# Start of the layer-0 input slab: early modulation rows, and the first normalisation done tile by tile

A Trainium2 kernel in Tile, reviewed for correctness before it was run.

## The reference

~~~python
import math
import jax, jax.numpy as jnp
from jax import lax
import numpy as np
D_MODEL = 2048
BATCH = 1
SEQ = 256
DEPTH = 2
EPS = 1e-5
RWKV_HEAD = 64
RWKV_HEADS = D_MODEL // 2 // RWKV_HEAD
RWKV_DIM = RWKV_HEADS * RWKV_HEAD
DECAY_LORA = 64
ICLR_LORA = 64
GATE_LORA = 128
RWKV_LN_EPS = 64e-5
RWKV_PROJ = 3 * RWKV_DIM + DECAY_LORA + ICLR_LORA + GATE_LORA
RWKV_SPLITS = [RWKV_DIM, 2 * RWKV_DIM, 3 * RWKV_DIM, 3 * RWKV_DIM + DECAY_LORA,
               3 * RWKV_DIM + DECAY_LORA + ICLR_LORA]
GDN_HEAD = 128
GDN_HEADS = D_MODEL // 2 // GDN_HEAD
GDN_DIM = GDN_HEADS * GDN_HEAD
GDN_CONV = 4
GDN_CHUNK = 64
GDN_PROJ = 4 * GDN_DIM + 2 * GDN_HEADS
MIX_DIM = RWKV_DIM + GDN_DIM
PROJ_EVEN = RWKV_PROJ + GDN_PROJ
SSM_DINNER = 2 * D_MODEL
SSM_HEAD = 64
SSM_HEADS = SSM_DINNER // SSM_HEAD
SSM_GROUPS = 8
SSM_STATE = 128
SSM_CONV = 4
SSM_CHUNK = 128
SSM_CONV_DIM = SSM_DINNER + 2 * SSM_GROUPS * SSM_STATE
SSM_PROJ = SSM_DINNER + SSM_CONV_DIM + SSM_HEADS
FFN_HIDDEN = ((8 * D_MODEL + 767) // 768) * 256
kernel_name = "hybrid_rwkv7_gdn_mamba2_adaln"
def rms_norm(x, eps=EPS):
    xf = x.astype(jnp.float32)
    return (xf * lax.rsqrt(jnp.mean(xf * xf, -1, keepdims=True) + eps)).astype(x.dtype)
def l2_normalize(x, eps=1e-6):
    return x * lax.rsqrt(jnp.sum(x * x, -1, keepdims=True) + eps)
def ada_modulation(c, w, b):
    mod = (jax.nn.silu(c) @ w + b)[:, None, :]
    shift, scale, gate = jnp.split(mod, 3, axis=-1)
    return shift, scale, gate
def token_shift(p):
    return jnp.pad(p, ((0, 0), (1, 0), (0, 0)))[:, :-1]
def causal_conv1d(x, w, b=None):
    K, C = w.shape
    y = lax.conv_general_dilated(x, w.astype(x.dtype)[:, None, :], window_strides=(1,),
                                 padding=[(K - 1, 0)], dimension_numbers=('NWC', 'WIO', 'NWC'),
                                 feature_group_count=C)
    return y if b is None else y + b
def rwkv7_mix(p, mu, w0, w2, a0, a2, g2, k_k, k_a, r_k, ln_w, ln_b):
    p = p.astype(jnp.float32)
    B, T, _ = p.shape
    p = p + mu * (token_shift(p) - p)
    r, k, v, pw, pa, pg = jnp.split(p, RWKV_SPLITS, axis=-1)
    w = -jax.nn.softplus(-(w0 + jnp.tanh(pw) @ w2)) - 0.5
    a = jax.nn.sigmoid(a0 + pa @ a2)
    g = jax.nn.sigmoid(pg) @ g2
    heads = lambda t: t.reshape(B, T, RWKV_HEADS, RWKV_HEAD)
    kk = l2_normalize(heads(k * k_k), 1e-24)
    k = k * (1.0 + (a - 1.0) * k_a)
    r, k, v, a = heads(r), heads(k), heads(v), heads(a)
    decay = jnp.exp(-jnp.exp(heads(w)))
    b = kk * a
    def step(S, inp):
        r_t, d_t, k_t, v_t, kk_t, b_t = inp
        sa = jnp.einsum('bhvk,bhk->bhv', S, kk_t)
        S = S * d_t[:, :, None, :] - sa[..., None] * b_t[:, :, None, :] + v_t[..., None] * k_t[:, :, None, :]
        return S, jnp.einsum('bhvk,bhk->bhv', S, r_t)
    S0 = jnp.zeros((B, RWKV_HEADS, RWKV_HEAD, RWKV_HEAD), jnp.float32)
    xs = tuple(jnp.moveaxis(t, 1, 0) for t in (r, decay, k, v, kk, b))
    _, y = lax.scan(step, S0, xs)
    y = jnp.moveaxis(y, 0, 1)
    mean = jnp.mean(y, -1, keepdims=True)
    var = jnp.mean(jnp.square(y - mean), -1, keepdims=True)
    y = ((y - mean) * lax.rsqrt(var + RWKV_LN_EPS)).reshape(B, T, RWKV_DIM) * ln_w + ln_b
    y = y + (jnp.sum(r * k * r_k, -1, keepdims=True) * v).reshape(B, T, RWKV_DIM)
    return y * g
def chunk_gated_delta_rule(q, k, v, g, beta):
    B, T, H, Dk = q.shape
    Dv = v.shape[-1]
    C = GDN_CHUNK
    N = T // C
    def chunks(t):
        t = jnp.moveaxis(t, 2, 1)
        return t.reshape(B, H, N, C, *t.shape[3:])
    q, k, v, g, beta = map(chunks, (q, k, v, g, beta))
    gc = jnp.cumsum(g, axis=-1)
    causal = jnp.tril(jnp.ones((C, C), bool))
    strict = jnp.tril(jnp.ones((C, C), bool), -1)
    decay = jnp.exp(jnp.where(causal, gc[..., :, None] - gc[..., None, :], -jnp.inf))
    kb = k * beta[..., None]
    a_mat = jnp.where(strict, jnp.einsum('bhnck,bhnsk->bhncs', kb, k) * decay, 0.0)
    eye = jnp.eye(C, dtype=a_mat.dtype)
    rhs = jnp.concatenate([v * beta[..., None], kb * jnp.exp(gc)[..., None]], -1)
    sol = lax.linalg.triangular_solve(a_mat + eye, rhs, left_side=True, lower=True, unit_diagonal=True)
    u, w = sol[..., :Dv], sol[..., Dv:]
    qk = jnp.einsum('bhnck,bhnsk->bhncs', q, k) * decay
    qg = q * jnp.exp(gc)[..., None]
    g_last = gc[..., -1]
    kd = k * jnp.exp(g_last[..., None] - gc)[..., None]
    def step(S, inp):
        u_c, w_c, qk_c, qg_c, kd_c, gl_c = inp
        v_new = u_c - jnp.einsum('bhck,bhkv->bhcv', w_c, S)
        o_c = jnp.einsum('bhck,bhkv->bhcv', qg_c, S) + jnp.einsum('bhcs,bhsv->bhcv', qk_c, v_new)
        S = S * jnp.exp(gl_c)[..., None, None] + jnp.einsum('bhck,bhcv->bhkv', kd_c, v_new)
        return S, o_c
    xs = tuple(jnp.moveaxis(t, 2, 0) for t in (u, w, qk, qg, kd, g_last))
    S0 = jnp.zeros((B, H, Dk, Dv), jnp.float32)
    _, o = lax.scan(step, S0, xs)
    o = jnp.moveaxis(o, 0, 2).reshape(B, H, T, Dv)
    return jnp.moveaxis(o, 1, 2)
def gated_deltanet_mix(p, conv_w, a_log, dt_bias, norm_w):
    p = p.astype(jnp.float32)
    B, T, _ = p.shape
    qkv, z, pb, pa = jnp.split(p, [3 * GDN_DIM, 4 * GDN_DIM, 4 * GDN_DIM + GDN_HEADS], axis=-1)
    qkv = jax.nn.silu(causal_conv1d(qkv, conv_w))
    q, k, v = [t.reshape(B, T, GDN_HEADS, GDN_HEAD) for t in jnp.split(qkv, 3, axis=-1)]
    q = l2_normalize(q) * GDN_HEAD ** -0.5
    k = l2_normalize(k)
    beta = jax.nn.sigmoid(pb)
    g = -jnp.exp(a_log) * jax.nn.softplus(pa + dt_bias)
    o = chunk_gated_delta_rule(q, k, v, g, beta)
    o = rms_norm(o) * norm_w * jax.nn.silu(z.reshape(B, T, GDN_HEADS, GDN_HEAD))
    return o.reshape(B, T, GDN_DIM)
def ssd_chunked_scan(x, dt, A, bm, cm):
    B, T, H, P = x.shape
    G, S = bm.shape[2], bm.shape[3]
    Hg = H // G
    C = SSM_CHUNK
    N = T // C
    xdt = (x * dt[..., None]).reshape(B, N, C, G, Hg, P)
    a = (dt * A).reshape(B, N, C, G, Hg)
    bm = bm.reshape(B, N, C, G, S)
    cm = cm.reshape(B, N, C, G, S)
    causal = jnp.tril(jnp.ones((C, C), bool))[:, :, None, None]
    def step(state, inp):
        x_c, a_c, b_c, c_c = inp
        acum = jnp.cumsum(a_c, axis=1)
        L = jnp.exp(jnp.where(causal, acum[:, :, None] - acum[:, None, :], -jnp.inf))
        cb = jnp.einsum('blgn,bsgn->blsg', c_c, b_c)
        y = jnp.einsum('blsg,blsgh,bsghp->blghp', cb, L, x_c)
        y = y + jnp.einsum('blgn,bghpn->blghp', c_c, state) * jnp.exp(acum)[..., None]
        a_last = acum[:, -1]
        w_s = jnp.exp(a_last[:, None] - acum)
        state = state * jnp.exp(a_last)[..., None, None] + jnp.einsum('bsgn,bsgh,bsghp->bghpn', b_c, w_s, x_c)
        return state, y
    xs = tuple(jnp.moveaxis(t, 1, 0) for t in (xdt, a, bm, cm))
    state0 = jnp.zeros((B, G, Hg, P, S), jnp.float32)
    _, y = lax.scan(step, state0, xs)
    return jnp.moveaxis(y, 0, 1).reshape(B, T, H, P)
def mamba2_mix(h, w_in, conv_w, conv_b, dt_bias, a_log, d_skip, norm_w, w_out):
    B, T, _ = h.shape
    zxbcdt = (h @ w_in).astype(jnp.float32)
    z, xbc, dt = jnp.split(zxbcdt, [SSM_DINNER, SSM_DINNER + SSM_CONV_DIM], axis=-1)
    xbc = jax.nn.silu(causal_conv1d(xbc, conv_w, conv_b))
    xs, bm, cm = jnp.split(xbc, [SSM_DINNER, SSM_DINNER + SSM_GROUPS * SSM_STATE], axis=-1)
    xs = xs.reshape(B, T, SSM_HEADS, SSM_HEAD)
    bm = bm.reshape(B, T, SSM_GROUPS, SSM_STATE)
    cm = cm.reshape(B, T, SSM_GROUPS, SSM_STATE)
    dt = jax.nn.softplus(dt + dt_bias)
    y = ssd_chunked_scan(xs, dt, -jnp.exp(a_log), bm, cm)
    y = y + xs * d_skip[:, None]
    y = (y.reshape(B, T, SSM_DINNER) * jax.nn.silu(z)).reshape(B, T, SSM_GROUPS, SSM_DINNER // SSM_GROUPS)
    y = rms_norm(y).reshape(B, T, SSM_DINNER) * norm_w
    return y.astype(h.dtype) @ w_out
def swiglu(h, w1, w3, w2):
    return (jax.nn.silu(h @ w1) * (h @ w3)) @ w2
def setup_inputs(seed: int = 0) -> dict:
    key = jax.random.key(seed)
    ks = iter(jax.random.split(key, 64))
    nrm = lambda shape, s: jax.random.normal(next(ks), shape, jnp.float32) * s
    uni = lambda shape, lo, hi: jax.random.uniform(next(ks), shape, jnp.float32, lo, hi)
    NE = (DEPTH + 1) // 2
    NO = DEPTH // 2
    def dt_bias(shape):
        dt = jnp.exp(uni(shape, math.log(1e-3), math.log(1e-1)))
        return dt + jnp.log(-jnp.expm1(-dt))
    return {
        "x": nrm((BATCH, SEQ, D_MODEL), 1.0),
        "c": nrm((BATCH, D_MODEL), 1.0),
        "ada_mix_w": nrm((DEPTH, D_MODEL, 3 * D_MODEL), 0.5 * D_MODEL ** -0.5),
        "ada_mix_b": nrm((DEPTH, 3 * D_MODEL), 0.02),
        "ada_ffn_w": nrm((DEPTH, D_MODEL, 3 * D_MODEL), 0.5 * D_MODEL ** -0.5),
        "ada_ffn_b": nrm((DEPTH, 3 * D_MODEL), 0.02),
        "hg_w_in": nrm((NE, D_MODEL, PROJ_EVEN), D_MODEL ** -0.5),
        "hg_w_out": nrm((NE, MIX_DIM, D_MODEL), MIX_DIM ** -0.5),
        "rwkv_mu": uni((NE, RWKV_PROJ), 0.0, 1.0),
        "rwkv_w0": uni((NE, RWKV_DIM), -6.0, -0.5),
        "rwkv_w2": nrm((NE, DECAY_LORA, RWKV_DIM), 0.5 * DECAY_LORA ** -0.5),
        "rwkv_a0": nrm((NE, RWKV_DIM), 0.1),
        "rwkv_a2": nrm((NE, ICLR_LORA, RWKV_DIM), ICLR_LORA ** -0.5),
        "rwkv_g2": nrm((NE, GATE_LORA, RWKV_DIM), GATE_LORA ** -0.5),
        "rwkv_k_k": 0.85 + nrm((NE, RWKV_DIM), 0.02),
        "rwkv_k_a": 1.0 + nrm((NE, RWKV_DIM), 0.02),
        "rwkv_r_k": nrm((NE, RWKV_HEADS, RWKV_HEAD), 0.1),
        "rwkv_ln_w": 1.0 + nrm((NE, RWKV_DIM), 0.02),
        "rwkv_ln_b": nrm((NE, RWKV_DIM), 0.02),
        "gdn_conv_w": nrm((NE, GDN_CONV, 3 * GDN_DIM), GDN_CONV ** -0.5),
        "gdn_a_log": jnp.log(uni((NE, GDN_HEADS), 1.0, 16.0)),
        "gdn_dt_bias": dt_bias((NE, GDN_HEADS)),
        "gdn_norm_w": 1.0 + nrm((NE, GDN_HEAD), 0.02),
        "ssm_w_in": nrm((NO, D_MODEL, SSM_PROJ), D_MODEL ** -0.5),
        "ssm_conv_w": nrm((NO, SSM_CONV, SSM_CONV_DIM), SSM_CONV ** -0.5),
        "ssm_conv_b": nrm((NO, SSM_CONV_DIM), 0.02),
        "ssm_dt_bias": dt_bias((NO, SSM_HEADS)),
        "ssm_a_log": jnp.log(uni((NO, SSM_HEADS), 1.0, 16.0)),
        "ssm_d": 1.0 + nrm((NO, SSM_HEADS), 0.02),
        "ssm_norm_w": 1.0 + nrm((NO, SSM_DINNER), 0.02),
        "ssm_w_out": nrm((NO, SSM_DINNER, D_MODEL), SSM_DINNER ** -0.5),
        "ffn_w1": nrm((DEPTH, D_MODEL, FFN_HIDDEN), D_MODEL ** -0.5),
        "ffn_w3": nrm((DEPTH, D_MODEL, FFN_HIDDEN), D_MODEL ** -0.5),
        "ffn_w2": nrm((DEPTH, FFN_HIDDEN, D_MODEL), FFN_HIDDEN ** -0.5),
        "final_norm_w": 1.0 + nrm((D_MODEL,), 0.02),
    }
def reference(x, c, ada_mix_w, ada_mix_b, ada_ffn_w, ada_ffn_b, hg_w_in, hg_w_out,
              rwkv_mu, rwkv_w0, rwkv_w2, rwkv_a0, rwkv_a2, rwkv_g2, rwkv_k_k, rwkv_k_a,
              rwkv_r_k, rwkv_ln_w, rwkv_ln_b, gdn_conv_w, gdn_a_log, gdn_dt_bias, gdn_norm_w,
              ssm_w_in, ssm_conv_w, ssm_conv_b, ssm_dt_bias, ssm_a_log, ssm_d, ssm_norm_w,
              ssm_w_out, ffn_w1, ffn_w3, ffn_w2, final_norm_w):
    for i in range(DEPTH):
        j = i // 2
        shift, scale, gate = ada_modulation(c, ada_mix_w[i], ada_mix_b[i])
        h = rms_norm(x) * (1.0 + scale) + shift
        if i % 2 == 0:
            p = h @ hg_w_in[j]
            y_a = rwkv7_mix(p[..., :RWKV_PROJ], rwkv_mu[j], rwkv_w0[j], rwkv_w2[j], rwkv_a0[j],
                            rwkv_a2[j], rwkv_g2[j], rwkv_k_k[j], rwkv_k_a[j], rwkv_r_k[j],
                            rwkv_ln_w[j], rwkv_ln_b[j])
            y_b = gated_deltanet_mix(p[..., RWKV_PROJ:], gdn_conv_w[j], gdn_a_log[j],
                                     gdn_dt_bias[j], gdn_norm_w[j])
            y = jnp.concatenate([y_a, y_b], axis=-1).astype(x.dtype) @ hg_w_out[j]
        else:
            y = mamba2_mix(h, ssm_w_in[j], ssm_conv_w[j], ssm_conv_b[j], ssm_dt_bias[j],
                           ssm_a_log[j], ssm_d[j], ssm_norm_w[j], ssm_w_out[j])
        x = x + gate * y
        shift, scale, gate = ada_modulation(c, ada_ffn_w[i], ada_ffn_b[i])
        h = rms_norm(x) * (1.0 + scale) + shift
        x = x + gate * swiglu(h, ffn_w1[i], ffn_w3[i], ffn_w2[i])
    return rms_norm(x) * final_norm_w
_first_inputs = setup_inputs
def setup_inputs(seed=0):
    import zlib
    import numpy as np
    out = dict(_first_inputs(seed))
    spreads = {}
    factors = {'rwkv_w2': 8.0,
     'rwkv_a0': 8.0,
     'rwkv_k_k': 8.0,
     'rwkv_k_a': 8.0,
     'rwkv_ln_w': 8.0,
     'rwkv_ln_b': 8.0,
     'gdn_a_log': 4.443,
     'gdn_norm_w': 8.0,
     'ssm_conv_b': 7.712,
     'ssm_d': 8.0,
     'ssm_norm_w': 8.0,
     'final_norm_w': 2.873}
    for name, (base, spread) in spreads.items():
        noise = np.random.default_rng([zlib.crc32(name.encode()), seed]).standard_normal(out[name].shape)
        drawn = base * np.exp(spread * noise) if base else spread * noise
        out[name] = __import__('jax').numpy.asarray(drawn.astype(out[name].dtype))
    for name, factor in factors.items():
        out[name] = (out[name] * factor).astype(out[name].dtype)
    return out
_narrow_inputs = setup_inputs
def setup_inputs(seed=0):
    out = dict(_narrow_inputs(seed))
    wider = {'ada_ffn_b': 4.32,
     'rwkv_k_k': 6.2,
     'rwkv_ln_w': 4.14,
     'rwkv_ln_b': 3.93,
     'gdn_a_log': 12.0,
     'gdn_dt_bias': 10.46,
     'gdn_norm_w': 5.87,
     'ssm_d': 4.22,
     'ssm_norm_w': 3.84,
     'final_norm_w': 3.3}
    for name, times in wider.items():
        mean = out[name].mean()
        out[name] = (mean + times * (out[name] - mean)).astype(out[name].dtype)
    return out
_drawn_inputs = setup_inputs
def setup_inputs(seed=0):
    import zlib
    import numpy as np
    out = dict(_drawn_inputs(seed))
    spreads = {}
    factors = {}
    for name, (base, spread) in spreads.items():
        noise = np.random.default_rng([zlib.crc32(name.encode()), seed]).standard_normal(out[name].shape)
        drawn = base * np.exp(spread * noise) if base else spread * noise
        out[name] = __import__('jax').numpy.asarray(drawn.astype(out[name].dtype))
    for name, factor in factors.items():
        out[name] = (out[name] * factor).astype(out[name].dtype)
    return out
~~~

## The kernel before

This version passed the check below.

Parts that the change does not touch are left out, as marked.

~~~python
import math
from contextlib import ExitStack
import numpy as np
import concourse.bass as bass
import concourse.tile as tile
from concourse import mybir
from concourse._compat import with_exitstack
F32 = mybir.dt.float32
F32R = mybir.dt.float32r
AF = mybir.ActivationFunctionType
ALU = mybir.AluOpType
AX = mybir.AxisListType
PSUM = bass.MemoryType.PSUM
DRAM = bass.MemoryType.DRAM
P = 128
T = 256
KT = 16
NH = 44
NHH = 22
EPS = 1e-5
KAPPA = -0.5 * math.exp(-0.5)
_COLS = [
# ... lines 23 to 26 left out
COL = {}
# ... lines 28 to 31 left out
NPRM = _n
_ROWS = [("gal", 8), ("gdt", 8), ("sal", 64), ("sdt", 64)]
ROW = {}
# ... lines 35 to 38 left out
NROW = _n
_CST = [("ident", 128), ("tri", 128), ("gmask", 256), ("lvl8", 64), ("lvl16", 64), ("blk2", 64), ("ones", 64)]
CST = {}
# ... lines 42 to 45 left out
NCST = _n
ORDER0 = [(q[0], int(q[1:])) for q in "r0 r1 z0 g0 r2 r3 g1 r4 z1 r5 g2 r6 r7 g3 z2 z3".split()]
LATENCY = 4.0
_AT = {q: i + (0.5 if q[0] == "z" else LATENCY) for i, q in enumerate(k + str(j) for k, j in ORDER0)}
YORDER0 = sorted(range(KT), key=lambda q: _AT[f"r{q}"] if q < 8 else max(_AT[f"g{q // 2 - 4}"], _AT[f"z{q // 2 - 4}"]))
CUTS = [0, 9, 12, 16]
FIRST0 = "gates v0 la lg r0 k0 r1 k1 v1 V0 Q0 K0 z0 z1".split()
def _names0():
    out = list(FIRST0)
    for k, j in ORDER0:
# ... lines 56 to 59 left out
        else:
            q = [f"z{2 * j}", f"z{2 * j + 1}"]
        out += [z for z in q if z not in out]
    return out
NAMES0 = _names0()
KE = 14
KM = 8
SLAB0, SLAB1, SLABF = len(FIRST0), 7, 8
STEP = 1
LAG = 4
SOON = 1000.0
INI = 6
RAW = 5
PIECE = 8
LEAD = 2
PARTS = 3
WORK0 = 6
WORK1 = 10
IDLE = 500.0
ADAS = 2
FILL = -500.0
LATE = 2000.0
DUE = 1.0
QUEUE = 0.0
EARLY = 48
PADS = 3
BURST = (3,)
SPARE = 3
FLIGHT = 4
INVERSES = 4
AHEAD = -600.0
BACKLOG = 4000.0
# ... lines 92 to 140 left out
def prepare(i):
# ... lines 142 to 155 left out
    ], 1)
    d["rows"] = np.concatenate([
        i["gdn_a_log"][0], i["gdn_dt_bias"][0], i["ssm_a_log"][0], i["ssm_dt_bias"][0]])[None, :]
    d["cst"] = _constants()
# ... lines 160 to 209 left out
class Clock:
# ... lines 211 to 231 left out
    def keys(self, x):
        b = getattr(x, "bass_ap", None)
        if b is None:
            return []
        q = b.tensor
        name = self.alias.get(q.name, q.name)
        ap = list(b.ap)
        if not name.startswith(("h", "y", "x", "t", "g", "R", "M")) or len(ap) < 2:
            return [name]
        f = 1
        for k in list(q.shape)[1:]:
            f *= k
        o = b.offset % f
        e = o + sum((k - 1) * st for st, k in ap[1:])
        return [(name, z) for z in range(o // 256, e // 256 + 1)]
    def cost(self, i, name):
# ... lines 248 to 260 left out
        if e == t.DVE:
            ps = any(getattr(getattr(x, "bass_ap", None), "tensor", None) is not None
                     and x.bass_ap.tensor.name.startswith("bank") for x in list(i.outs) + list(i.ins))
            if name in ("tensor_scalar", "tensor_copy") and not ps:
                return 65.0 + 0.53 * n
            return (130.0 if name == "scalar_tensor_tensor" else 70.0) + 1.05 * n
# ... lines 267 to 271 left out
    def issue(self, i, name):
# ... lines 273 to 275 left out
        for x in i.ins:
            for k in self.keys(x):
                w = self.wr.get(k)
                if w is not None:
                    t = max(t, w[0] + self.lag(w[1], e))
        for x in i.outs:
            for k in self.keys(x):
                for d in (self.wr, self.rd):
                    w = d.get(k)
                    if w is not None:
                        t = max(t, w[0] + self.lag(w[1], e))
        if dma:
# ... lines 288 to 302 left out
class Ordered:
# ... lines 304 to 306 left out
    def __getattr__(self, name):
        f = getattr(self._eng, name)
        def call(*a, **k):
            n = len(self._tc.nc.cur_bb.bb.instructions)
            r = f(*a, **k)
            for i in self._tc.nc.cur_bb.bb.instructions[n:]:
                p = self._last.get(i.engine)
                if p is not None:
                    self._tc.add_manual_dep(
# ... lines 316 to 322 left out
class Chain:
    def __init__(self, gen, after):
        self.gen, self.after = gen, after
        self.ready, self.done, self.wait, self.running = 0.0, False, None, False
@with_exitstack
def trunk(ctx: ExitStack, tc: tile.TileContext, I, out):
    nc = tc.nc
    clock = Clock()
    V, S, G, PE, SP = (Ordered(tc, e, clock) for e in (nc.vector, nc.scalar, nc.gpsimd, nc.tensor, nc.sync))
    pool = lambda name, bufs=1, **k: ctx.enter_context(tc.tile_pool(name=name, bufs=bufs, **k))
# ... lines 333 to 339 left out
    ET = mybir.EngineType
# ... lines 341 to 351 left out
    banks = [pp_.tile([P, 512], F32, name=f"bank{q}") for q in range(8)]
# ... lines 353 to 355 left out
    mine = [[]]
    def bank(keep=False, spare=SPARE):
        if keep and len(mine) == 1:
            force(lambda: len(busy) < 8 - spare)
        q = min((q for q in range(8) if q not in busy),
                key=lambda q: clock.since(bname[q]))
        busy.add(q)
        if not keep:
            mine[-1].append(q)
        return banks[q]
    def release(*ts):
        for t in ts:
            if isinstance(t, list):
# ... lines 369 to 371 left out
                t = t[0]
            busy.discard(next(q for q in range(8) if banks[q] is t))
    def step(c):
        mine.append([])
# ... lines 376 to 379 left out
        except StopIteration:
            c.done = True
            chains.remove(c)
        c.running = False
        c.ready = max(clock.mark, c.ready)
        clock.mark = m
        busy.difference_update(mine.pop())
    def blocked(c):
        return c.running or any(not a.done for a in c.after) or (c.wait is not None and not c.wait())
    def run():
        again = True
        while again:
            again = False
            pe = clock.at(ET.PE)
            for c in list(chains):
# ... lines 395 to 406 left out
    def force(stop):
        while not stop():
            c = min((c for c in chains if not blocked(c)), key=lambda c: c.ready)
            fill_ada(c.ready - IDLE)
            step(c)
    def drain():
        force(lambda: not chains)
    x_in = tc.tile_pool(name="xin", bufs=1, side="right", reuse_waits="tile")
    x0 = x_in.__enter__().tile([P, KT, T], F32, name="xin")
    cst = cp.tile([P, NCST], F32, name="cst")
    prm = cp.tile([P, NPRM], F32, name="prm")
    rows = cp.tile([P, NROW], F32, name="rows")
    silc = cp.tile([P, 2048], F32, name="silc")
    SP.dma_start(silc, I["crow"].to_broadcast([P, 2048]))
    S.dma_start(x0, I["xT"])
    S.dma_start(cst, I["cst"])
    S.dma_start(prm, I["prm"])
    S.activation(silc, silc, AF.Silu)
    hhi = cp.tile([P, KT, T], F32R, name="hhi")
    hlo = cp.tile([P, KT, T], F32R, name="hlo")
    h2 = (hhi, hlo)
    def K(name, n=None):
        w = dict(_CST)[name] if n is None else n
        return cst[:, CST[name]:CST[name] + w]
    zeros = cp.tile([P, 1], F32R, name="zeros")
    S.activation(zeros, cst[:, CST["blk2"] + 2:CST["blk2"] + 3], AF.Copy)
    ident, tri = K("ident"), K("tri")
    ones1 = K("ones", 64)
    gmask = cst[:, CST["tri"]:CST["tri"] + 384]
    def prc(name, j=0, n=1):
        return prm[:, COL[name] + j:COL[name] + j + n]
    def rowc(name):
        o = ROW[name]
        return rows[:, o:o + dict(_ROWS)[name]]
    half_neg = cp.tile([P, 4], F32, name="half_neg")
    G.memset(half_neg, -0.5)
    half_pos = cp.tile([P, 4], F32, name="half_pos")
    G.memset(half_pos, 0.5)
    mod = cp.tile([P, 4, 48], F32, name="mod")
    seq, adaq = [], []
    def pieces(phase):
        r, o = [], 0
        for n in sizes(phase):
            r.append(("w", I[phase][o:o + n * P * P].rearrange("(p f) -> p f", p=P), n))
            o += n * P * P
        return r
    def plan(w, adas):
        a = [r + (e,) for r in adas for e in range(2)]
        adaq.extend(r + (len(seq) + int(DUE * i * len(w) / len(a)),) for i, r in enumerate(a))
        seq.extend(w)
    ada_of = lambda l, qs: [(l, q, n) for q in qs for n in range(16)]
    w0, wf1 = pieces("in0"), pieces("ffn1")
    for n in range(KT + 1):
        if n < KT:
            seq.extend(("a", 0, r, n) for r in (1, 0))
        if n > 0:
            seq.extend(w0.pop(0) for _ in halves(SLAB0))
    plan(w0 + pieces("out0"), ada_of(0, (2,)) + ada_of(1, (1, 0)))
    plan(pieces("ffn0"), ada_of(1, (2,)) + ada_of(2, (1, 0, 2)))
    plan(pieces("in1") + pieces("out1"), ada_of(3, (1, 0)))
    plan(wf1[:88], ada_of(3, (2,)))
    plan(wf1[88:], [])
    rawt = [wp.tile([P, 1024], F32, name=f"raw{q}") for q in range(RAW)]
    rname = [name_of(t) for t in rawt]
    rfree = list(range(RAW))
    ini = ExitStack()
    inip = ini.enter_context(tc.tile_pool(name="ini", bufs=1, reuse_waits="tile"))
    init = [inip.tile([P, 2, 1024], F32, name=f"ini{q}") for q in range(INI)]
    iname = [name_of(t) for t in init]
    ifree = list(range(INI))
    st = {"raw": 0, "item": 0, "off": 0}
    lows = []
    raws, parts, known, sums = {}, [], set(), {}
    after_ada = {}
    adat = [wp.tile([P, 1024], F32, name=f"adat{q}") for q in range(ADAS)]
    aname = [name_of(t) for t in adat]
    adas = []
    def load_ada(t, l, r, n, e):
        SP.dma_start(t, I["ada"][l, 16 * r + n, e])
    def issue_raw(upto=-1):
        while st["raw"] < len(seq):
            it = seq[st["raw"]]
            free, names = (rfree, rname) if it[0] == "w" else (ifree, iname)
            if not free:
                return
            q = min(free, key=lambda q: clock.since(names[q]))
            if st["raw"] > upto and clock.since(names[q]) > clock.at(ET.PE) + QUEUE:
                return
            free.remove(q)
            if it[0] == "w":
                SP.dma_start(rawt[q][:, :it[2] * P], it[1])
            else:
                l, r, n = it[1:]
                SP.dma_start(init[q], I["ada"][l, 16 * r + n].rearrange("e p f -> p e f"))
            raws[st["raw"]] = q
            st["raw"] += 1
    def free_raw(q):
        rfree.append(q)
        issue_raw()
    def issue_ada():
        while adaq and len(adas) < ADAS and adaq[0][4] <= st["item"] + EARLY:
            q = next(q for q in range(ADAS) if q not in [a[0] for a in adas])
            if adas and clock.since(aname[q]) > clock.at(ET.PE) + QUEUE:
                return
            adas.append((q,) + adaq.pop(0))
            load_ada(adat[q], *adas[-1][1:5])
    def ada_half(t, l, r, n, e):
        if e == 0:
            sums[l, r, n] = cp.tile([P, 1], F32, tag="adap", name=nm("adap"), bufs=6)
        pt = sums[l, r, n]
        o = mod[:, l, 16 * r + n:16 * r + n + 1] if e else pt
        V.tensor_tensor_reduce(t, t, silc[:, 1024 * e:1024 * (e + 1)], 1.0,
                               pt if e else prc("adab", 48 * l + 16 * r + n), ALU.mult, ALU.add, o)
        if e:
            if r == 1:
                V.tensor_scalar(o, o, 1.0, None, ALU.add)
            known.add((l, r, n))
    def fill_ada(until=None):
        issue_ada()
        while adas:
            q, l, r, n, e, due = adas[0]
            v = clock.at(ET.DVE)
            if until is None:
                until = clock.at(ET.PE) + (LATE if due <= st["item"] else FILL)
            if v > until or clock.since(aname[q]) > until:
                return
            take_ada()
    def take_ada():
        q = adas.pop(0)
        ada_half(adat[q[0]], *q[1:5])
        issue_ada()
    def modc(l, r, n):
        while (l, r, n) not in known:
            if not adas:
                q = adaq[0][:4] + (0,)
                adaq[0] = q
                issue_ada()
            take_ada()
        return mod[:, l, 16 * r + n:16 * r + n + 1]
    def split_next():
        while st["item"] < len(seq):
            i = st["item"]
            issue_raw(i)
            force(lambda: st["raw"] > i)
            it, q = seq[i], raws[i]
            if it[0] == "a":
                raws.pop(i)
                st["item"] += 1
                l, r, n = it[1:]
                t = init[q].rearrange("p e f -> p (e f)")
                o = mod[:, l, 16 * r + n:16 * r + n + 1]
                V.tensor_tensor_reduce(t, t, silc, 1.0, prc("adab", 48 * l + 16 * r + n), ALU.mult, ALU.add, o)
                if r == 1:
                    V.tensor_scalar(o, o, 1.0, None, ALU.add)
                known.add((l, r, n))
                ifree.append(q)
                issue_raw()
                hook(it[1:4])
                if not after_ada:
                    hook()
                continue
            n = min(PIECE, it[2] - st["off"])
            if 0 < it[2] - st["off"] - n < PIECE // 2:
                n = (it[2] - st["off"] + 1) // 2
            a, b = st["off"] * P, (st["off"] + n) * P
            hi = wp.tile([P, PIECE * P], F32R, tag="whi", name=nm("whi"), bufs=PARTS)
            lo = wp.tile([P, PIECE * P], F32R, tag="wlo", name=nm("wlo"), bufs=PARTS)
            S.activation(hi[:, :b - a], rawt[q][:, a:b], AF.Copy)
            parts.append((hi, lo, n))
            st["off"] += n
            end = st["off"] == it[2]
            if end:
                st["off"] = 0
                st["item"] += 1
                raws.pop(i)
            lows.append((hi, lo, a, b, q, end))
            return
    def low_parts():
        while lows:
            hi, lo, a, b, q, end = lows.pop(0)
            V.tensor_tensor(lo[:, :b - a], rawt[q][:, a:b], hi[:, :b - a].bitcast(F32), ALU.subtract)
            if end:
                free_raw(q)
    hooks = []
    def hook(row=None):
        while hooks:
            hooks.pop(0)()
        if row in after_ada:
            hooks.append(after_ada.pop(row))
    def prefetch():
        while len(parts) < PARTS - 1 and st["item"] < len(seq):
            split_next()
    def lin_tile(ps, act, kts, first=True, last=True):
        lin_tiles([ps], act, kts, [first], [last])
    def lin_tiles(pss, act, kts, first, last):
        kts = list(kts)
        units = [(ps, kt, f and kt == kts[0], z and kt == kts[-1])
                 for ps, f, z in zip(pss, first, last) for kt in kts]
        while units:
            hi, lo, n = next_piece()
            m = len(kts) if any(first) and len(pss) > 1 else n
            for i in range(0, n, m):
                products(units[i:i + m], hi, lo, i, act)
            del units[:n]
    def next_piece():
        if not parts:
            split_next()
        low_parts()
        piece = parts.pop(0)
        while len(parts) < PARTS - 2 and st["item"] < len(seq):
            split_next()
        return piece
    def products(units, hi, lo, o, act):
        ahi, alo = act
        n = len(units)
        lag = min(LAG, n)
        w = lambda t, i: t[:, (o + i) * P:(o + i + 1) * P]
        for i in range(n + lag):
            if i < n:
                ps, kt, a, z = units[i]
                PE.matmul(ps, w(hi, i), ahi[:, kt, :], start=a, stop=False)
                PE.matmul(ps, w(hi, i), alo[:, kt, :], start=False, stop=False)
            if i >= lag:
                ps, kt, a, z = units[i - lag]
                PE.matmul(ps, w(lo, i - lag), ahi[:, kt, :], start=False, stop=z)
            if i % STEP == STEP - 1 or i == n + lag - 1:
                low_parts()
                issue_raw()
                run()
                if max(clock.at(ET.DVE), clock.at(ET.Activation)) < clock.at(ET.PE) + SOON:
                    prefetch()
                fill_ada()
    def clear(b):
        PE.matmul(b, zeros.to_broadcast([P, P]), zeros.to_broadcast([P, 512]), start=True, stop=False)
    def lin_slab(ps, act, ahead):
        last = {name_of(p): i for i, p in enumerate(ps)}
        for q in last:
            clear(banks[bname.index(q)])
        n = LEAD + 1
        for kt in range(KT):
            for k in range(n + 1) if kt == 0 else (kt + n,):
                for i, q in enumerate((k, k - 1)):
                    if 0 <= q < KT:
                        ahead(q, i)
            units = [(p, kt, False, kt == KT - 1 and last[name_of(p)] == i) for i, p in enumerate(ps)]
            while units:
                hi, lo, w = next_piece()
                products(units[:w], hi, lo, 0, act)
                del units[:w]
    def split(hi, lo, src):
        S.activation(hi, src, AF.Copy)
        V.tensor_tensor(lo, src, hi.bitcast(F32), ALU.subtract)
    def rpow(o, ps, n, scale, eps, expo=half_neg):
        t = mp.tile([P, 4], F32, tag="rpow", name=nm("rpow"), bufs=4)
# ... lines 661 to 666 left out
    def sum_sq(sq):
        if "a" not in sqa:
            sqa["a"] = cp.tile([P, T], F32, tag="sqacc", name=nm("sqacc"), bufs=1)
# ... lines 670 to 672 left out
    def rstd_x():
# ... lines 674 to 677 left out
        r = cp.tile([P, 2], F32, tag="rstd", name=nm("rstd"), bufs=2)
# ... lines 679 to 683 left out
    def scaled(l, t, x, kt):
        S.activation(t[:, kt, :], x[:, kt, :], AF.Copy, scale=modc(l, 1, kt))
    def shifted(l, u, kt, stage):
        sh = modc(l, 0, kt)
        if stage == 0:
            S.activation(hhi[:, kt, :], u, AF.Identity, bias=sh)
        else:
            V.scalar_tensor_tensor(hlo[:, kt, :], u, sh, hhi[:, kt, :].bitcast(F32), ALU.add, ALU.subtract)
    def norm_mod(l, t):
        rb = rstd_x()
        t = xt[t]
        def ahead(kt, stage):
# ... lines 696 to 699 left out
            shifted(l, t[:, kt, :], kt, stage)
            if stage and kt == KT - 1:
                release(rb)
        return ahead
    def out_tiles(l, m, ps, x, nxt=None):
        ms = range(m, m + len(ps))
        for o, m in zip(ps, ms):
            V.scalar_tensor_tensor(x[:, m, :], o, modc(l, 2, m), x[:, m, :], ALU.mult, ALU.add)
        if nxt is None:
            return
        last = nxt[0] == 4
# ... lines 711 to 713 left out
        sq = [mp.tile([P, T], F32, tag="sq", name=nm("sq"), bufs=1) if last else nxt[1][:, m, :] for m in ms]
# ... lines 715 to 722 left out
    def ffn(l, x, told, tnew):
# ... lines 724 to 727 left out
        with tc.tile_pool(name=f"ffn{l}", bufs=1, reuse_waits="tile") as fp:
            ghi = fp.tile([P, NHH, T], F32R, name=f"ghi{l}")
            glo = fp.tile([P, NHH, T], F32R, name=f"glo{l}")
            for half in range(2):
                for jj in range(NHH):
# ... lines 733 to 738 left out
                    s = fp.tile([P, T], F32, tag="fs", name=nm("fs"), bufs=2)
                    g = fp.tile([P, T], F32, tag="fg", name=nm("fg"), bufs=2)
# ... lines 741 to 751 left out
    class Claim:
# ... lines 753 to 760 left out
        def put(self, *vs):
            for v in vs:
                i = next(i for i, o in enumerate(self.owner) if o[0] is v)
                self.free.append(self.owner.pop(i)[1])
        def end(self):
# ... lines 766 to 772 left out
    def fill(pool, mx, name, shape, n, zero=None):
        pool.clear()
        for q in range(n):
            pool.append(mx.tile(shape, F32, name=f"{name}{q}"))
            if zero is not None:
                G.memset(zero(pool[-1]), 0.0)
    MS = P * P + P
    zheld = {8: [], 16: []}
    class Slot:
        def __init__(self, q, mx):
            self.big = mx.tile([P, 4 * T + 2 * 258], F32, name=f"Big{q}")
            self.a = mx.tile([P, 512], F32, name=f"Ra{q}")
            self.b = mx.tile([P, 512], F32, name=f"Rb{q}")
            self.sm = [mx.tile([P, 12], F32, name=f"sm{q}_{i}") for i in range(4)]
    class Inverse:
        def __init__(self, q, ip):
            self.q = slice(64 * (q % 2), 64 * (q % 2) + 64)
            self.scrA = dr.tile([4 * MS], F32, name=f"scrA{q}")
            self.scrU = dr.tile([4 * MS], F32, name=f"scrU{q}")
            self.nAT = ip.tile([P, 512], F32, name=f"nAT{q}")
            self.U = ip.tile([P, 512], F32, name=f"U{q}")
            self.Tm = ip.tile([P, 512], F32, name=f"Tm{q}")
# ... lines 795 to 801 left out
    def tri_inverse(zt, sl):
# ... lines 803 to 806 left out
        L, W, X = U[sl.q, 64:128], U[sl.q, 0:64], Tm[sl.q, 0:64]
# ... lines 808 to 827 left out
        for b in (8, 16):
# ... lines 829 to 831 left out
            z = zt[b]
            yield lambda: not zheld[b]
            zheld[b].append(1)
            ps = bank()
# ... lines 836 to 890 left out
    def conv_silu(rel, items):
        pads = yield from take(pfree, len(items))
        ws = yield from claim(len(items))
        tl = []
        for (o, src, w, bias), c in zip(items, pads):
            y = ws.get()
            S.activation(c[:, 3:], src, AF.Copy)
            if bias is None:
                S.activation(y, src, AF.Copy, scale=w[3])
            else:
                S.activation(y, src, AF.Identity, scale=w[3], bias=bias)
            tl.append((o, w, c, y))
        release(*rel)
# ... lines 904 to 929 left out
    def open_x(name):
        xg[name] = tc.tile_pool(name=name, bufs=1, side="right", reuse_waits="tile")
        x = xg[name].__enter__().tile([P, KT, T], F32, name=name)
# ... lines 933 to 936 left out
    def layer0(pss):
        with tc.tile_pool(name="y0", bufs=1, reuse_waits="tile") as yp:
            ymix = yp.tile([P, KT, T], F32, name="ymix0")
            part = yp.tile([P, KE - KM, T], F32, name="part0")
            c = CUTS[-2]
            with tc.tile_pool(name="mi0", bufs=1, reuse_waits="tile") as ip, \
                    tc.tile_pool(name="mx0", bufs=1, reuse_waits="tile") as mx:
# ... lines 944 to 952 left out
                drain()
            x = open_x("x0")
            load_x = lambda m: SP.dma_start(x[:, m:m + 4, :], I["xT"][:, m:m + 4, :])
            for m in (0, KM):
                load_x(m)
            t = open_x("t0")
            partial(c, KT, ymix, chain_of, pss)
            for m in (4, KM + 4):
# ... lines 961 to 973 left out
    def half(b, i):
        return b[:, i * T:(i + 1) * T]
    def both(ps, kts, first, last):
        if len(kts) <= 4:
            lin_tiles([half(ps, i) for i in range(2)], h2, kts, [first] * 2, last)
        else:
            for i in range(2):
                lin_tile(half(ps, i), h2, kts, first, last[i])
    def partial(a, b, ymix, chain_of, pss):
        force(lambda: all(c.done for q in YORDER0[a:b] for c in chain_of[q]))
        for kt in range(a, b):
            split(hhi[:, kt, :], hlo[:, kt, :], ymix[:, YORDER0[kt], :])
        for m in range(KM // 2):
            if a == 0:
                pss.append(bank(True))
                clear(pss[-1])
            both(pss[m], range(a, b), False, [False, b == KT])
    def mixer0(ymix, mx, ip, pss):
        zt = {b: ip.tile([P, 512], F32, name=f"z{b}") for b in (8, 16)}
# ... lines 993 to 1010 left out
        pre = mx.tile([P, 26 + 16 + 8], F32, name="pre0")
# ... lines 1012 to 1016 left out
        oka = mx.tile([P, 8], F32, name="oka")
# ... lines 1018 to 1039 left out
        la = mx.tile([P, T], F32, name="la")
        lg = mx.tile([P, T], F32, name="lg")
# ... lines 1042 to 1100 left out
    def rwkv_pair(j, src, rel, la, lg, lora, hp, mx, ip, zt, ymix):
# ... lines 1102 to 1113 left out
        th3 = n2(thw)
        S.activation(th3[:, :, 1:], n2(pa[:, 0:T]), AF.Tanh, scale=0.5, bias=hw0[:, jc])
        S.activation(ta, pa[:, T:2 * T], AF.Tanh, scale=0.5, bias=ha0[:, jc])
        V.tensor_scalar(th3[:, :, 1:], th3[:, :, 1:], 1.0, None, ALU.add)
        for n in range(2):
# ... lines 1119 to 1122 left out
        c3, cc3 = n2(c), n2(cc)
        V.tensor_tensor(cc3, c3, c3[:, :, 64:65].to_broadcast([P, 2, 129]), ALU.subtract)
        f = sl.sm[0][:, 0:2]
        V.tensor_tensor(f[:, 0:1], cc[:, 128:129], c[:, 129 + 64:129 + 65], ALU.add)
# ... lines 1127 to 1136 left out
        AQ = sl.a
# ... lines 1138 to 1143 left out
        yield
        S.activation(ta, ta, AF.Identity, scale=hka[:, jc], bias=oka[:, jc])
        rk = ta
        V.tensor_tensor(rk, k, ta, ALU.mult)
# ... lines 1148 to 1170 left out
        GM = sl.big[:, 0:1536].rearrange("p (m c) -> p m c", m=4)
# ... lines 1172 to 1184 left out
        U = iv.U
        RS, y = nAT[:, 0:T], nAT[:, T:2 * T]
        bv, g2, S0 = iv.Tm[:, 0:T], iv.Tm[:, T:T + P], iv.Tm[:, T + P:2 * T]
        R, SA = RS[:, 0:P], RS[:, P:T]
# ... lines 1189 to 1193 left out
        for n in range(2):
            ns = slice(n * P, (n + 1) * P)
            pr = bank()[:, 0:P]
            if n == 1:
                mm(pr, AQ4[:, 1, 0, :], S0, True, False)
            for h in range(2):
                hs = slice(64 * h, 64 * h + 64)
# ... lines 1201 to 1213 left out
            if n == 0:
                pst = bank()[:, 0:P]
                mm(pst, tok[:, 384:512], tok[:, 0:P], True, False)
                mm(pst, tok[:, 256:384], SA, False, True)
                for h in range(2):
                    hs = slice(64 * h, 64 * h + 64)
                    S.activation(S0[hs, hs], pst[hs, hs], AF.Copy, scale=f[hs, 1:2])
            py = ps_y[:, ns]
            if n == 1:
                mm(py, AQ4[:, 1, 1, :], S0, True, False)
            for h in range(2):
                m = 2 * n + h
                o = lambda c: py[c, 64 * h:64 * h + 64]
                ts = slice(n * P + 64 * h, n * P + 64 * h + 64)
                mm2(o, GM[:, m, 2 * P:3 * P], tok[:, ts], n == 0, False)
                mm2(o, GM[:, m, 0:P], SA[:, 64 * h:64 * h + 64], False, n == 0 or h == 1)
            if n == 0:
                yield
# ... lines 1232 to 1239 left out
        yield
        V.tensor_tensor(h4(yc), h4(y), st_[:, 0:4].unsqueeze(2).to_broadcast([P, 4, 64]), ALU.subtract)
        S.activation(ysq, yc, AF.Square)
        V.tensor_reduce(st_[:, 4:8], h4(ysq), AX.X, ALU.add)
# ... lines 1244 to 1251 left out
        yf = RS
        S.activation(yf, ps_o[:, 0:T], AF.Identity, scale=prc("lnw", j), bias=prc("lnb", j))
        V.tensor_tensor(yf, yf, ps_o[:, T:2 * T], ALU.add)
        pg = bank()
# ... lines 1256 to 1259 left out
    def gdn_gates(mx, src, rel, g0):
        t = lambda s, n=16: mx.tile([P, n], F32, name="gg" + s)
# ... lines 1262 to 1284 left out
        scr = dr.tile([16, P], F32, name="gscr")
# ... lines 1286 to 1293 left out
        wse = t("wse", 8)
        V.tensor_tensor(wse, lastr, gcc[:, 0:8], ALU.subtract)
        S.activation(wse, wse, AF.Exp)
        g0["g"] = beta, gcc, egc, negc, wse, scr
# ... lines 1298 to 1302 left out
    def gdn_pair(j, own, g0, mx, ip, zt, ymix):
# ... lines 1304 to 1310 left out
        for i in range(2):
# ... lines 1312 to 1314 left out
            E = half(iv.Tm, i)
# ... lines 1316 to 1322 left out
            for n in range(2):
                S.activation(E[:, n * P:(n + 1) * P], E[:, n * P:(n + 1) * P], AF.Relu, scale=-1.0,
                             bias=gcc[:, 8 * n + h:8 * n + h + 1])
            S.activation(E, E, AF.Exp, scale=-1.0)
            V.tensor_tensor(n2(E), n2(E), tri.unsqueeze(1).to_broadcast([P, 2, P]), ALU.mult)
# ... lines 1328 to 1366 left out
        U = iv.U
# ... lines 1368 to 1445 left out
    def layer1(x, told):
# ... lines 1447 to 1450 left out
        with tc.tile_pool(name="y1", bufs=1, reuse_waits="tile") as yp:
            ymix = yp.tile([P, 32, T], F32, name="ymix1")
            with tc.tile_pool(name="mx1", bufs=1, reuse_waits="tile") as mx:
                mixer1(ymix, mx, pss)
                for kt in range(KT):
                    split(hhi[:, kt, :], hlo[:, kt, :], ymix[:, kt, :])
                for m in range(16):
                    ps = bank(True)
# ... lines 1459 to 1463 left out
            with tc.tile_pool(name="yo1", bufs=1, reuse_waits="tile") as fp:
                yhi = fp.tile([P, KT, T], F32R, name="yhi1")
                ylo = fp.tile([P, KT, T], F32R, name="ylo1")
# ... lines 1467 to 1473 left out
    def mixer1(ymix, mx, pss):
        fill(wfree, mx, "w", [P, 260], WORK1)
        fill(pfree, mx, "pad", [P, T + 3], PADS, lambda q: q[:, 0:3])
        t1 = lambda s, n: mx.tile([P, n], F32, name="s1" + s)
        pre = [t1(s, n) for s, n in (("hdt", 128), ("ac", 128), ("wsd", 64))]
        scr = dr.tile([P, P], F32, name="sscr")
        prev = spawn(ssd_steps(pss.pop(0), pre, scr))
        t = lambda s, n=T, b=1, tag=None: mx.tile([P, n], F32, tag="m" + (tag or s), name=nm("m" + s), bufs=b)
# ... lines 1482 to 1548 left out
    def ssd_steps(pr, pre, scr):
# ... lines 1550 to 1565 left out
        V.tensor_copy(ac, ps2[:, 0:128])
        V.tensor_tensor(wsd, ps2[:, 128:192], ac[:, 0:64], ALU.subtract)
        S.activation(wsd, wsd, AF.Exp)
        yield
# ... lines 1570 to 1575 left out
    def ssd_group(g, bT, cT, xs, pre, t, ymix, zs):
# ... lines 1577 to 1579 left out
        M = t("ar", 2048, 1)
# ... lines 1581 to 1606 left out
        V.scalar_tensor_tensor(n2(cbm), n2(ps[:, 0:T]), 0.25, tri.unsqueeze(1).to_broadcast([P, 2, P]),
                               ALU.mult, ALU.mult)
        btok = t("btok", P)
        S.activation(btok, ps[:, 256:384], AF.Copy, scale=0.5)
        for n in range(2):
            for h in range(8):
                q = n * 8 + h
                S.activation(M[:, q * P:(q + 1) * P], M[:, q * P:(q + 1) * P], AF.Relu, scale=-1.0,
                             bias=ac[:, 64 * n + 8 * g + h:64 * n + 8 * g + h + 1])
            yield
        G.tensor_tensor(h8(ce), h8(ce), cT[:, P:T].unsqueeze(1).to_broadcast([P, 8, P]), ALU.mult)
        yield
        pst = bank()
        mm(pst, btok, xw, True, True)
        state = t("state", 512, 1)
        S.activation(state, pst, AF.Copy, scale=0.5)
        yield
        for n in range(2):
            ns = slice(n * 1024, (n + 1) * 1024)
            S.activation(M[:, ns], M[:, ns], AF.Exp, scale=-1.0)
            Mn = h8(M[:, ns])
            V.tensor_tensor(Mn, Mn, cbm[:, n * P:(n + 1) * P].unsqueeze(1).to_broadcast([P, 8, P]),
                            ALU.mult)
            yield
        yield lambda: len(zs) > g and all(c.done for c in zs[g])
        sd2 = t("sd2", 4, 2)
        V.tensor_scalar(sd2, prc("sd", 4 * g, 4), 0.5, None, ALU.mult)
        for i2 in range(2):
            psy = bank(True)
            for i in range(2):
                for n in range(2):
                    for e in range(2):
                        h = 4 * i2 + 2 * i + e
                        q = n * 8 + h
                        o = psy[64 * e:64 * e + 64, i * T + n * P:i * T + (n + 1) * P]
                        xd = xdt[:, n * 512 + h * 64:n * 512 + (h + 1) * 64]
                        mm(o, xd, M[:, q * P:(q + 1) * P], True, n == 0)
                    if n == 1:
                        for e in range(2):
                            h = 4 * i2 + 2 * i + e
                            o = psy[64 * e:64 * e + 64, i * T + P:i * T + 2 * P]
                            mm(o, state[:, h * 64:(h + 1) * 64], ce[:, h * P:(h + 1) * P], False, True)
                if i == 0:
                    yield
            for i in range(2):
                q = 2 * i2 + i
                o, y = xs[:, q * T:(q + 1) * T], ymix[:, 4 * g + q, :]
                V.scalar_tensor_tensor(o, o, sd2[:, q:q + 1], psy[:, i * T:(i + 1) * T], ALU.mult, ALU.add)
                V.tensor_tensor(y, y, o, ALU.mult)
            release(psy)
            yield
    t0 = open_x("tin")
    pq = bank(True)
    for kt in range(KT):
        S.activation(t0[:, kt, :], x0[:, kt, :], AF.Square)
    for n in range(2):
        for kt in range(KT):
            mm(pq[:, 64 * n:64 * n + 64], t0[:, kt, n * P:(n + 1) * P], ones1, kt == 0, kt == KT - 1)
    r0 = cp.tile([P, 2], F32, tag="rstd", name=nm("rstd"), bufs=2)
    rpow(r0, pq[:, 0:128:64], 2, 1.0 / 2048, EPS)
    release(pq)
    pq = bank(True)
    bcast_tok(pq, r0)
    rb0 = inip.tile([P, T], F32, name="rb0")
    S.activation(rb0, pq[:, 0:T], AF.Copy)
    release(pq)
    S.dma_start(rows, I["rows"].to_broadcast([P, NROW]))
    for kt in range(KT):
        G.tensor_tensor(x0[:, kt, :], x0[:, kt, :], rb0, ALU.mult)
    def first(kt):
        def f():
            u = t0[:, kt, :]
            S.activation(u, x0[:, kt, :], AF.Identity, scale=modc(0, 1, kt), bias=modc(0, 0, kt))
            S.activation(hhi[:, kt, :], u, AF.Copy)
            G.tensor_tensor(hlo[:, kt, :], u, hhi[:, kt, :].bitcast(F32), ALU.subtract)
        return f
    for kt in range(KT):
        after_ada[(0, 0, kt)] = first(kt)
    pss, pre_ = [bank(True, 1) for q in range(SLAB0 // 2)], {}
    for i, q in enumerate(FIRST0):
        if i % 2 == 0:
            share = [pss[i // 2], 2]
        pre_[q] = (pss[i // 2][:, i % 2 * T:(i % 2 + 1) * T], share)
    lin_slab([pre_[q][0] for q in FIRST0], h2, lambda kt, stage: None)
    ini.close()
    close_x("tin")
    x_in.__exit__(None, None, None)
    x = layer0(pre_)
    ffn(1, x, "t0", "t0b")
    layer1(x, "t0b")
    ffn(3, x, "t1", None)
    rb = rstd_x()
    for q in range(4):
        o = x[:, 4 * q:4 * q + 4, :]
        V.tensor_tensor(o, o, rb[:, 0:T].unsqueeze(1).to_broadcast([P, 4, T]), ALU.mult)
        SP.dma_start(out[:, 4 * q:4 * q + 4, :], o)
    close_x("x0")
def kernel(**inputs):
    import concourse.bacc as bacc
    from concourse.bass_utils import run_bass_kernel_spmd
    d = prepare(inputs)
    nc = bacc.Bacc("TRN2", target_bir_lowering=False, num_devices=1)
    aps = {k: nc.dram_tensor("in_" + k, v.shape, F32, kind="ExternalInput").ap() for k, v in d.items()}
    out = nc.dram_tensor("out_0", (P, KT, T), F32, kind="ExternalOutput").ap()
    with tile.TileContext(nc) as tc:
        trunk(tc, aps, out)
    r = run_bass_kernel_spmd(nc, [{"in_" + k: v for k, v in d.items()}], core_ids=[0])
    y = r.results[0]["out_0"]
    return np.ascontiguousarray(y.transpose(1, 0, 2).reshape(2048, T).T)[None]
~~~

## The change

The first four layer-0 modulation rows should be loaded and reduced on VectorE before the RMS-norm of the input is computed, so their DMAs and reductions overlap the squares and the norm matmuls. The hooks that build `hhi` and `hlo` are queued but held until the row scale `rb0` exists. The GpSimd multiplication of `x0` by `rb0` is spread out: three tiles go up front, and each `first(kt)` hook then normalises tile `kt + 3`.

~~~diff
--- before.py
+++ after.py
@@ -473,9 +473,9 @@
     inip = ini.enter_context(tc.tile_pool(name="ini", bufs=1, reuse_waits="tile"))
     init = [inip.tile([P, 2, 1024], F32, name=f"ini{q}") for q in range(INI)]
     iname = [name_of(t) for t in init]
     ifree = list(range(INI))
-    st = {"raw": 0, "item": 0, "off": 0}
+    st = {"raw": 0, "item": 0, "off": 0, "hold": True}
     lows = []
     raws, parts, known, sums = {}, [], set(), {}
     after_ada = {}
     adat = [wp.tile([P, 1024], F32, name=f"adat{q}") for q in range(ADAS)]
@@ -542,10 +542,14 @@
                 adaq[0] = q
                 issue_ada()
             take_ada()
         return mod[:, l, 16 * r + n:16 * r + n + 1]
-    def split_next():
+    def split_next(rows=None):
         while st["item"] < len(seq):
+            if rows is not None:
+                rows -= 1
+                if rows < 0:
+                    return
             i = st["item"]
             issue_raw(i)
             force(lambda: st["raw"] > i)
             it, q = seq[i], raws[i]
@@ -588,9 +592,9 @@
             if end:
                 free_raw(q)
     hooks = []
     def hook(row=None):
-        while hooks:
+        while hooks and not st["hold"]:
             hooks.pop(0)()
         if row in after_ada:
             hooks.append(after_ada.pop(row))
     def prefetch():
@@ -1655,8 +1659,22 @@
                 V.tensor_tensor(y, y, o, ALU.mult)
             release(psy)
             yield
     t0 = open_x("tin")
+    def normed(kt):
+        G.tensor_tensor(x0[:, kt, :], x0[:, kt, :], rb0, ALU.mult)
+    def first(kt):
+        def f():
+            u = t0[:, kt, :]
+            if kt + 3 < KT:
+                normed(kt + 3)
+            S.activation(u, x0[:, kt, :], AF.Identity, scale=modc(0, 1, kt), bias=modc(0, 0, kt))
+            S.activation(hhi[:, kt, :], u, AF.Copy)
+            G.tensor_tensor(hlo[:, kt, :], u, hhi[:, kt, :].bitcast(F32), ALU.subtract)
+        return f
+    for kt in range(KT):
+        after_ada[(0, 0, kt)] = first(kt)
+    split_next(4)
     pq = bank(True)
     for kt in range(KT):
         S.activation(t0[:, kt, :], x0[:, kt, :], AF.Square)
     for n in range(2):
@@ -1670,19 +1688,12 @@
     rb0 = inip.tile([P, T], F32, name="rb0")
     S.activation(rb0, pq[:, 0:T], AF.Copy)
     release(pq)
     S.dma_start(rows, I["rows"].to_broadcast([P, NROW]))
-    for kt in range(KT):
-        G.tensor_tensor(x0[:, kt, :], x0[:, kt, :], rb0, ALU.mult)
-    def first(kt):
-        def f():
-            u = t0[:, kt, :]
-            S.activation(u, x0[:, kt, :], AF.Identity, scale=modc(0, 1, kt), bias=modc(0, 0, kt))
-            S.activation(hhi[:, kt, :], u, AF.Copy)
-            G.tensor_tensor(hlo[:, kt, :], u, hhi[:, kt, :].bitcast(F32), ALU.subtract)
-        return f
-    for kt in range(KT):
-        after_ada[(0, 0, kt)] = first(kt)
+    for kt in range(3):
+        normed(kt)
+    st["hold"] = False
+    hook()
     pss, pre_ = [bank(True, 1) for q in range(SLAB0 // 2)], {}
     for i, q in enumerate(FIRST0):
         if i % 2 == 0:
             share = [pss[i // 2], 2]
~~~

## The check

The check is the build for the chip, then a run in the instruction-level simulator with its race detector on. The run must end, and the outputs must be finite and agree with the reference within bounds. The ways it can end:

A. it passes
B. a data race: two accesses to the same memory (SBUF, PSUM or DRAM) that nothing orders, a PSUM bank conflict among them
C. a semaphore race: a wait that different increments can meet, or an increment or clear that is not ordered with a wait and can change what the wait sees
D. deadlock or hang: instructions wait on each other for ever, whether the build finds the cycle, the simulator stops, or the run times out
E. NaN or inf turns up in an output or on the way
F. wrong values: finite, but they differ from the reference by more than the check allows
G. a read of memory that was never written or still holds another tile's data, or an access out of bounds
H. the build refuses the kernel: no space, an operand or instruction that the hardware rules do not allow, or a check of the builder such as low-precision accumulation
I. the chip stops the program with an error

## The review, before the run

**Early rows.** The sequence starts with `("a",0,1,0)`, `("a",0,0,0)`, `("a",0,1,1)`, `("a",0,0,1)`, because weights are appended only when `n > 0`, after that trip's rows. `split_next(4)` counts 3, 2, 1, 0 through these four and returns at -1, before any weight item. No `whi` or `wlo` tile is touched. The parameter `rows` shadows the SBUF tile `rows` only inside `split_next`, whose body never uses that tile.

**Builder state.** `force` would take `min` of an empty sequence if a row were not issued, since no chains exist yet. `issue_raw(i)` issues in order with `INI=6` free buffers, so `st["raw"] > i` already holds for items 0 to 3. `after_ada` is filled before the call, so `if not after_ada: hook()` does not fire early.

**Inputs of the early reductions.** `V.tensor_tensor_reduce` reads `silc`, `prm` and an `ini` tile. The loads and the Silu of `silc` come earlier in the trace, and Tile orders them by data dependency.

**Held hooks.** While `hold` is true, rows (0,0,0) and (0,0,1) only append `first(0)` and `first(1)`. `normed` closes over `rb0`, which is assigned later, but no hook can run before `st["hold"] = False`. That line follows both the write of `rb0` and `normed(0..2)`. The explicit `hook()` then runs both hooks, with `mod` known for both tiles.

**Normalisation coverage.** Up front: tiles 0, 1, 2. `first(0)` to `first(12)` do tiles 3 to 15, and the guard `kt + 3 < KT` stops there. Each tile is scaled exactly once, and before its own `first(kt)` because hooks run in order. All sixteen squares are traced before the first in-place multiply, so the mean square sees the raw `x0`.

**Reuse of `t0`.** `first(kt)` overwrites a square in `t0` that PE read for `pq`. Those matmuls come earlier in the trace, so Tile places a write-after-read wait. The old code had the same reuse.

**`hhi`/`hlo` before use.** Weights for tile n-1 follow rows (0,1,n) and (0,0,n). The hook call of row (0,1,n) runs `first(n-1)` for n of 3 or more. Tiles 0 and 1 are done by the explicit call. At n=2 nothing is pending, and `first(2)` waits for row (0,1,3), ahead of its weights. After row (0,0,15), `after_ada` is empty and the last hook runs at once. Prefetching follows the same sequence and cannot reorder this.

**Pool lifetimes.** `rb0` lives in `inip`, and its last use is `normed(15)` inside `lin_slab`. `ini.close()`, `close_x("tin")` and the exit of `x_in` all come later. No new tile is allocated, so space is unchanged.

**Deadlock and semaphores.** `Ordered` chains each engine in trace order, and every data dependency also points forward in the trace. Reloading an `ini` buffer waits on a reduction already traced. No manual semaphore is added.

**PSUM.** `pq` still takes one kept bank and releases it twice before the slab claims seven. The bank order may differ through the clock, but each bank here is one tile, and Tile orders two engines' accesses to it.

**Numerics.** The operations, engines and operands per tile are the same as before. Only their trace order moves.

**Least trusted place.** The schedule is driven by `Clock`, and the early reductions shift VectorE and DMA times. Later choices in `prefetch`, `fill_ada`, `run` and `bank` may therefore change and reach a bank or claim order not seen before. The gates on `busy`, `rfree` and `parts` enforce counts rather than times, so this risk is small. The part that cannot be closed is the chain code not shown.

Chances: A 93%, B 1%, C 0.5%, D 2%, E 0.5%, F 1%, G 1%, H 0.8%, I 0.2%.

Forecast: A

## The result

The version passed the check. It also gave the right result on a Trainium2 chip.

## An earlier try

An earlier version of this change read memory that it had not written, or went out of bounds:

~~~text
RuntimeError: Attempt to read data for sbuf tensor hhi_90 (id: 11) accessed memory that's uninitialized
~~~

From that version to this one:

~~~diff
--- before.py
+++ after.py
@@ -1654,21 +1654,25 @@
                     yield
             for i in range(2):
                 q = 2 * i2 + i
                 o, y = xs[:, q * T:(q + 1) * T], ymix[:, 4 * g + q, :]
                 V.scalar_tensor_tensor(o, o, sd2[:, q:q + 1], psy[:, i * T:(i + 1) * T], ALU.mult, ALU.add)
                 V.tensor_tensor(y, y, o, ALU.mult)
             release(psy)
             yield
     t0 = open_x("tin")
+    def normed(kt):
+        G.tensor_tensor(x0[:, kt, :], x0[:, kt, :], rb0, ALU.mult)
     def first(kt):
         def f():
             u = t0[:, kt, :]
+            if kt + 3 < KT:
+                normed(kt + 3)
             S.activation(u, x0[:, kt, :], AF.Identity, scale=modc(0, 1, kt), bias=modc(0, 0, kt))
             S.activation(hhi[:, kt, :], u, AF.Copy)
             G.tensor_tensor(hlo[:, kt, :], u, hhi[:, kt, :].bitcast(F32), ALU.subtract)
         return f
     for kt in range(KT):
         after_ada[(0, 0, kt)] = first(kt)
     split_next(4)
     pq = bank(True)
     for kt in range(KT):
@@ -1679,21 +1683,22 @@
     r0 = cp.tile([P, 2], F32, tag="rstd", name=nm("rstd"), bufs=2)
     rpow(r0, pq[:, 0:128:64], 2, 1.0 / 2048, EPS)
     release(pq)
     pq = bank(True)
     bcast_tok(pq, r0)
     rb0 = inip.tile([P, T], F32, name="rb0")
     S.activation(rb0, pq[:, 0:T], AF.Copy)
     release(pq)
     S.dma_start(rows, I["rows"].to_broadcast([P, NROW]))
-    for kt in range(KT):
-        G.tensor_tensor(x0[:, kt, :], x0[:, kt, :], rb0, ALU.mult)
+    for kt in range(3):
+        normed(kt)
     st["hold"] = False
+    hook()
     pss, pre_ = [bank(True, 1) for q in range(SLAB0 // 2)], {}
     for i, q in enumerate(FIRST0):
         if i % 2 == 0:
             share = [pss[i // 2], 2]
         pre_[q] = (pss[i // 2][:, i % 2 * T:(i % 2 + 1) * T], share)
     lin_slab([pre_[q][0] for q in FIRST0], h2, lambda kt, stage: None)
     ini.close()
     close_x("tin")
     x_in.__exit__(None, None, None)
~~~

## Why

The riskiest place is the hand-over from the held hooks to the slab, and the earlier try decides it. The sequence starts with rows (0,1,0), (0,0,0), (0,1,1), (0,0,1), and then come the weights for input tile 0. `split_next(4)` consumes exactly those four rows. Each shift row appends one hook, so `first(0)` and `first(1)` are waiting when it returns.

A queued hook runs only when some later code calls `hook`. In the version before the change, `lin_slab` itself consumed row (0,1,1), and that row's `hook(it[1:4])` ran `first(0)` ahead of the first weights. In the new version that row is handled while `hold` is true, so its call runs nothing. The next item in the sequence is a weight, and a weight item does not call `hook`.

The earlier try cleared `st["hold"]` and went straight to the slab. The fourteen blocks of one input tile do not fit one raw tile of 1024 columns, which holds eight, so they need at least two items. `next_piece` splits the first item, pops it, and refills `parts` with one more piece, since `PARTS - 2` is 1. That piece is also weights of tile 0. `products` then issues `PE.matmul(ps, w(hi, i), ahi[:, kt, :], start=a, stop=False)` with `kt` 0, before any call has run `first(0)`. The tool reported a read of uninitialised `hhi_90`, which fits this count.

The present version adds `hook()` after `st["hold"] = False`. It runs both waiting hooks, so tiles 0 and 1 of `hhi` and `hlo` are written ahead of the first slab matmul that reads them in trace order, and Tile adds the wait. For later tiles the old pattern resumes: scale row n runs `first(n - 1)`, and after the last shift row `if not after_ada:` runs the final hook.

The hold is needed too. Without it, row (0,1,1) would run `first(0)` inside `split_next(4)`, before `rb0` is assigned, and `normed(3)` would stop the trace with a Python error. That is not run.

The in-place scaling of `x0` is the second place. `for kt in range(3):` does tiles 0 to 2, and `normed(kt + 3)` in `first(0)` to `first(12)` does tiles 3 to 15, each once. Tile j is scaled by `first(j - 3)`, ahead of the read in `first(j)`. A range of 2 would leave tile 2 unscaled and a range of 4 would scale tile 3 twice. Both would leave finite but wrongly scaled values in that tile; neither is run, so whether the check's bounds would catch them is not shown.

The squares are the third place. All sixteen reads of `x0` by `AF.Square` are traced before the first `normed`, so the mean uses raw input. `first` overwrites `t0` only after the `pq` matmuls that read it are traced, so a write-after-read dependency exists.

Two edits separate the earlier try from this version: the spread scaling and the `hook()` call. No run separates them. The scaling writes only `x0`, while before the slab `hhi` is written only by the hooks, so the call is what cures the reported read. The evidence does not say whether the new order is faster, nor which matmul raised the error.

## On a chip

One thing to check on a chip is the short same-engine chains, such as `V.tensor_tensor_reduce` writing `o` just before `V.tensor_scalar(o, o, 1.0, None, ALU.add)`; the Trainium skill's page "VectorE: DVE Perf Modes" reports stale reads on hardware when a VectorE instruction reads what the one before it wrote with no semaphore between them, measured there on other pairs of instructions. Here Tile has to place that wait, and the reported result on a chip was right. Other runs and timings on a chip rest on nothing shown.

## The review in hindsight

The forecast of A was right. The deciding step was under "`hhi`/`hlo` before use": "Tiles 0 and 1 are done by the explicit call." With the count of four rows that stop before any weight, this is the point at which the code places the earlier try's failure, and the review traced which row runs which hook for the tiles after it. The coverage count for `normed` was also worked out with numbers and holds.

The ranking could have been sharper. The review gave its least trust to `Clock` and the choices that follow from it, and to the chain code not shown; it closed the hook hand-over correctly under "Held hooks" and "`hhi`/`hlo` before use" but did not say what would fail without the call. The place with the thinnest margin was that hand-over: one builder call stands between the queued hooks and a matmul on unwritten `hhi`. Asking which later call would run `first(0)` if `hook()` were absent would have shown that the next items after the four rows are the weights of tile 0, and a weight item does not call `hook`.

## What to carry to other kernels

When queued work is held back and released later, clearing the flag runs nothing: find the next call that drains the queue and check that it comes before the first consumer. When items are consumed ahead of the place that used to consume them, list the side effects their handling had there, because the consumer may have relied on one. When an up-front loop is split between a prologue and later hooks, count that every index is done once and ahead of its reader.
